# A change to a kernel

A Trainium2 kernel in raw Bass. Each change is traced through the code before it is run; then its result is given, and at the end why.

## The inputs

From the reference program:

~~~python
D_MODEL = 1024
BATCH = 1
SEQ = 256
DEPTH = 2
N_HEADS = 8
QK_NOPE_DIM = 128
QK_ROPE_DIM = 64
QK_DIM = QK_NOPE_DIM + QK_ROPE_DIM
V_HEAD_DIM = 128
Q_LORA_RANK = 384
KV_LORA_RANK = 256
ROPE_THETA = 10000.0
Q_BLOCK = 128
POOL_WINDOWS = (2, 4, 8, 16)
N_POOL_GROUPS = 4
POOL_GROUP_DIM = 128
POOL_DIM = N_POOL_GROUPS * POOL_GROUP_DIM
N_BRANCHES = 2
IN_DIM = POOL_DIM + Q_LORA_RANK + KV_LORA_RANK + QK_ROPE_DIM + N_BRANCHES * D_MODEL
SPLIT_POINTS = (POOL_DIM,
                POOL_DIM + Q_LORA_RANK,
                POOL_DIM + Q_LORA_RANK + KV_LORA_RANK,
                POOL_DIM + Q_LORA_RANK + KV_LORA_RANK + QK_ROPE_DIM)
D_FF = 2816
NORM_EPS = 1e-6
kernel_name = "macaron_gated_pool_mla_trunk"
_drawn_inputs = setup_inputs
def setup_inputs(seed: int = 0) -> dict:
    key = jax.random.key(seed)
    ks = jax.random.split(key, 24)
    f32 = jnp.float32
    def w(k, shape, fan_in):
        return jax.random.normal(k, shape, f32) * (fan_in ** -0.5)
    def gain(k, shape):
        return 1.0 + 0.02 * jax.random.normal(k, shape, f32)
    L, D = DEPTH, D_MODEL
    offsets = jax.random.randint(ks[1], (BATCH, 1), 0, 4096, dtype=jnp.int32)
    positions = offsets + jnp.arange(SEQ, dtype=jnp.int32)[None, :]
    return {
        "x": jax.random.normal(ks[0], (BATCH, SEQ, D), f32),
        "positions": positions,
        "norm_ffn1": gain(ks[2], (L, D)),
        "ffn1_up": w(ks[3], (L, D, 2 * D_FF), D),
        "ffn1_down": w(ks[4], (L, D_FF, D), D_FF),
        "norm_mix": gain(ks[5], (L, D)),
        "w_in": w(ks[6], (L, D, IN_DIM), D),
        "b_gate": 0.02 * jax.random.normal(ks[7], (L, N_BRANCHES * D), f32),
        "pool_maps": w(ks[8], (L, N_POOL_GROUPS, POOL_GROUP_DIM, POOL_GROUP_DIM), POOL_GROUP_DIM),
        "pool_scale": 1.0 + 0.1 * jax.random.normal(ks[9], (L, POOL_DIM), f32),
        "w_pool_proj": w(ks[10], (L, POOL_DIM, D), POOL_DIM),
        "q_latent_norm": gain(ks[11], (L, Q_LORA_RANK)),
        "w_uq": w(ks[12], (L, Q_LORA_RANK, N_HEADS * QK_DIM), Q_LORA_RANK),
        "kv_latent_norm": gain(ks[13], (L, KV_LORA_RANK)),
        "w_ukv": w(ks[14], (L, KV_LORA_RANK, N_HEADS * (QK_NOPE_DIM + V_HEAD_DIM)), KV_LORA_RANK),
        "w_attn_proj": w(ks[15], (L, N_HEADS * V_HEAD_DIM, D), N_HEADS * V_HEAD_DIM),
        "w_out": w(ks[16], (L, D, D), D),
        "norm_ffn2": gain(ks[17], (L, D)),
        "ffn2_up": w(ks[18], (L, D, 2 * D_FF), D),
        "ffn2_down": w(ks[19], (L, D_FF, D), D_FF),
        "final_norm": gain(ks[20], (D,)),
    }
def setup_inputs(seed=0):
    import zlib
    import numpy as np
    out = dict(_drawn_inputs(seed))
    spreads = {}
    factors = {'norm_ffn1': 4.667,
     'norm_mix': 4.07,
     'b_gate': 8.0,
     'q_latent_norm': 8.0,
     'kv_latent_norm': 8.0,
     'norm_ffn2': 5.67,
     'final_norm': 2.956}
    for name, (base, spread) in spreads.items():
        noise = np.random.default_rng([zlib.crc32(name.encode()), seed]).standard_normal(out[name].shape)
        drawn = base * np.exp(spread * noise) if base else spread * noise
        out[name] = __import__('jax').numpy.asarray(drawn.astype(out[name].dtype))
    for name, factor in factors.items():
        out[name] = (out[name] * factor).astype(out[name].dtype)
    return out
~~~

## The kernel

This version passes the check below. Parts that the changes do not touch are left out, as marked.

~~~python
import numpy as np
from contextlib import ExitStack
import concourse.bass as bass
from concourse import mybir
F32 = mybir.dt.float32
F32R = mybir.dt.float32r
I32 = mybir.dt.int32
ACT = mybir.ActivationFunctionType
ALU = mybir.AluOpType
AX = mybir.AxisListType
P = 128
S, D, DEPTH = 256, 1024, 2
TB = S // P
KD = D // P
HEADS, NOPE, ROPE, VD = 8, 128, 64, 128
QK = NOPE + ROPE
QR, KVR = 384, 256
WINDOWS = (2, 4, 8, 16)
PG = len(WINDOWS)
# ... lines 20 to 22 left out
EPS = 1e-6
THETA = 10000.0
SCALE = float(QK) ** -0.5
MASKED = -1e30
CH = 256
# ... lines 28 to 33 stand in the diff
C_POOL, C_Q, C_KV, C_GATE = 0, POOL, POOL + QR, POOL + QR + KVR + ROPE
KVW = KVR + ROPE
FFN_GROUPS = 3 * NCH
M_Q, M_KV, M_POOL, M_G0, M_G1, M_G2, M_MAPS, M_G3 = 0, 2, 4, 6, 8, 10, 12, 13
# ... lines 38 to 41 left out
MIX_GROUPS = M_WO + 4
MIX0 = FFN_GROUPS
FFN2_0 = FFN_GROUPS + MIX_GROUPS
GROUPS = 2 * FFN_GROUPS + MIX_GROUPS
# ... lines 46 to 55 left out
NORM_T_BANK = ((6, 7), (0, 2))
MERGE_T_BANK = ((6, 7), (3, 1))
def shape_constants():
    ident = np.eye(P, dtype=np.float32)
# ... lines 60 to 69 left out
    half = ROPE // 2
    freq = np.float32(THETA) ** (-np.arange(0, ROPE, 2, dtype=np.float32) / np.float32(ROPE))
    freq = freq.astype(np.float32)
    quarter = np.float32(np.pi / 2)
# ... lines 74 to 85 left out
class Event:
    def __init__(self, sem, per_layer, first=0):
        self.sem, self.per_layer, self.first = sem, per_layer, first
    def upto(self, layer, n):
        return layer * self.per_layer + (n + self.first)
def trunk(nc, x_in, positions, gains, ffn1_up, ffn1_down, w_in, b_gate, pool_maps, pool_scale,
          w_pool_proj, q_latent_norm, w_uq, kv_latent_norm, w_ukv, w_attn_proj, w_out,
          ffn2_up, ffn2_down, c_ident, c_causal, c_window, c_inv_count, c_rotary, out):
    with ExitStack() as ctx:
        def sb(name, shape, dt=F32):
            return ctx.enter_context(nc.sbuf_tensor(name, shape, dt))
        def sem(name):
            return ctx.enter_context(nc.semaphore(name))
        def event(name, per_layer, first=0):
            return Event(sem(name), per_layer, first)
        x = sb("x", [P, TB, D])
        xs = sb("xs", [P, TB, D])
        raw = sb("raw", [P, RING, GROUP])
        w_hi = sb("w_hi", [P, RING, GROUP], F32R)
        w_lo = sb("w_lo", [P, RING, GROUP], F32R)
        xT = sb("xT", [P, 2, KD, S], F32R)
        pair1 = sb("pair1", [P, 2, KD, S], F32R)
        small_T = sb("small_T", [P, 2, 4 * S], F32R)
# ... lines 109 to 114 left out
        ident = sb("ident", [P, P])
# ... lines 116 to 118 left out
        gain = sb("gain", [P, D])
# ... lines 120 to 123 left out
        stat = sb("stat", [P, 32])
        psum = ctx.enter_context(nc.psum_tensor("psum", [P, 8, N512], F32))
# ... lines 126 to 141 left out
        NSQ, NMS, NRS = 0, 2, 4
        LSQ, LMS, LRS = 6, 10, 14
        SMX, SNM, SSUM, SINV = 18, 22, 26, 28
        stat2 = sb("stat2", [P, 2, 16])
        half_neg, neg_one = sb("half_neg", [P, 2]), sb("neg_one", [P, 4])
# ... lines 147 to 154 left out
        causal_f = turns[:, 0:P]
        window_f = gates[:, 1, 2 * S:8 * S]
        square_junk = scores[:, :, :].rearrange("p a n -> p (a n)")[:, 0:D]
# ... lines 158 to 173 stand in the diff
        normed = [event(f"normed{h}", 3 * TB, TB) for h in range(2)]
        norm_tr = event("norm_tr", 3 * QUARTERS, QUARTERS)
        norm_hi = event("norm_hi", 3 * QUARTERS, QUARTERS)
        norm_lo = event("norm_lo", 3 * QUARTERS, QUARTERS)
        sq_done = event("sq_done", 3 * TB)
        ms_done = event("ms_done", 3 * TB)
        rstd_done = event("rstd_done", 3 * TB)
        gu_done = event("gu_done", 2 * NCH)
# ... lines 182 to 186 left out
        y_done = event("y_done", 3 + 2 + 3)
# ... lines 188 to 209 left out
        ups, downs = (ffn1_up, ffn2_up), (ffn1_down, ffn2_down)
        def blk(t):
            return slice(t * P, (t + 1) * P)
        def flat(v, i):
            return v[:, i].rearrange("p a n -> p (a n)")
        def products(eng, L, ev, i, t, g):
            if t == 0:
                eng.wait_ge(ev.sem, ev.upto(L, i + 1))
            else:
                eng.wait_ge(w_used.sem, w_used.upto(L, g + 1))
        def quarter(s, h, t):
            return QUARTERS * (s - 1) + TB * h + t + 1
        def normed_count(s, t):
            return TB * (s - 1) + t + 1
        def half(h):
            return slice(h * N512, (h + 1) * N512)
        def part_count(p, part):
            return PART_ORDER.index((p, part)) + 1
        def y_ready(eng, L, s, h, t):
            n = TB * h + t
            if s != 2:
                g = FFN_GROUPS if s == 1 else GROUPS
                if n == 3:
                    eng.wait_ge(w_used.sem, w_used.upto(L, g))
# ... lines 234 to 239 left out
        def tr_view(bank):
            return psum[:, bank, :].rearrange("p (k n) -> p k n", k=4)
# ... lines 242 to 273 left out
        def split_pieces(m):
# ... lines 275 to 284 left out
            def src(a, b):
# ... lines 286 to 293 left out
        def _(sp):
            def load(L, q, r, src, dst=None):
# ... lines 296 to 298 left out
                sp.wait_ge(w_lo_done.sem, w_lo_done.upto(L, RING * q + r + 1 - RING))
                sp.sem_inc(loads_begun, 1)
                sp.dma_start(dst, src).then_inc(raw_landed[r], 16)
            def load_up(L, f, q, r, j, a):
                src = ups[f][L, a * 4 * P:(a + 1) * 4 * P, :].rearrange("(k p) (u n) -> p k u n", p=P, u=2)
                dst = raw[:, r, :].rearrange("p (k u n) -> p k u n", k=4, u=2)
                load(L, q, r, src[:, :, 0, bass.ds(j * CH, CH)], dst[:, :, 0, :])
# ... lines 306 to 330 stand in the diff
                return pool.dma_start(dst, src.to_broadcast(list(dst.shape))).then_inc(landed, 16)
# ... lines 332 to 338 stand in the diff
                    pool.dma_start(pos_col_i[:, :], positions.rearrange("b (t p) -> p (b t)", p=P)).then_inc(pos_landed, 16)
                pool.dma_start(causal_f, c_causal).then_inc(const_landed, 16)
                pool.dma_start(window_f, c_window).then_inc(const_landed, 16)
# ... lines 342 to 344 left out
            def rsqrt(dst, src, width, done):
                return pool.tensor_tensor(dst, src, half_neg[:, 0:width], ALU.pow).then_inc(done.sem, 1)
            def norm_rsqrt(L, s):
                for t in range(TB):
                    pool.wait_ge(ms_done.sem, ms_done.upto(L, TB * s + t + 1))
                    rsqrt(stat[:, NRS + t:NRS + t + 1], stat[:, NMS + t:NMS + t + 1], 1, rstd_done)
# ... lines 351 to 362 left out
            def rotary_angles():
# ... lines 364 to 371 left out
                pool.wait_ge(ident_landed, 16)
# ... lines 373 to 386 left out
            def normalise(L, p):
                row, st = scores[:, p % 2, :], stat2[:, p % 2, :]
                pool.wait_ge(exp_done.sem, exp_done.upto(L, p + 1))
                pool.tensor_tensor(st[:, 12:16], st[:, 8:12], neg_one[:, :], ALU.pow).then_inc(inv_done.sem, 1)
# ... lines 391 to 395 left out
            def gained(h, t):
                pool.tensor_tensor(xs[:, t, half(h)], x[:, t, half(h)], gain[:, half(h)],
                                   ALU.mult).then_inc(normed[h].sem, 1)
            def second_half(L, s):
                pool.wait_ge(gain_landed, (L * 3 + s) * 16)
                for t in range(TB):
                    pool.wait_ge(x_ready.sem, x_ready.upto(L, quarter(s, 1, t)))
                    gained(1, t)
            def next_gain(L, s):
                for h in range(2):
                    pool.wait_ge(normed[h].sem, normed[h].upto(L, normed_count(s, TB - 1)))
                broadcast(gain[:, :], gains[bass.ds(L * 3 + s + 1, 1), :], gain_landed)
            pool.wait_ge(exponent_set, 2)
            def rest(L):
# ... lines 410 to 417 left out
                for i in range(2):
                    pool.wait_ge(lat_ms.sem, lat_ms.upto(L, i + 1))
                    rs = stat[:, LRS + 2 * i:LRS + 2 * i + 2]
                    rsqrt(rs, stat[:, LMS + 2 * i:LMS + 2 * i + 2], 2, lat_rstd)
                    pool.wait_ge(lat_rstd.sem, lat_rstd.upto(L, i + 1))
                    pool.tensor_tensor(rs, rs, stat[:, NRS:NRS + TB], ALU.mult).then_inc(lat_scale.sem, 1)
                for p in range(PAIRS):
                    normalise(L, p)
# ... lines 426 to 455 stand in the diff
                else:
                    r = m - MIX_GROUPS
                    split(L, FFN2_0 // RING, r, None, UPS[r] + 1)
            def high(L, after, n, dst, src, done):
                act.wait_ge(after.sem, after.upto(L, n))
                act.activation(dst, src, ACT.Copy).then_inc(done.sem, 1)
            def squares(L, s):
                for t in range(TB):
                    act.wait_ge(x_ready.sem, x_ready.upto(L, quarter(s, 1, t)))
                    if t:
# ... lines 466 to 475 stand in the diff
                if isinstance(j, int) and j == 0:
                    act.wait_ge(rstd_done.sem, rstd_done.upto(L, 2 * TB * f + TB))
                for t in range(TB):
                    products(act, L, gu_done, f * NCH + j, t, gu_group(f, j))
                    act.activation(silu_sb[:, t, :], psum[:, GU_BANK + t, 0:CH], ACT.Silu,
                                   scale=rstd(t)).then_inc(silu_done.sem, 1)
            def hidden(L, f, j):
                high(L, hid_tr, f * NCH + j + 1, small_T[:, 0, hid_cols(j)], psum[:, TR_BANK, :], hid_hi)
            def ffn(L, f):
                q0 = f * FFN2_0 // RING
# ... lines 486 to 488 left out
                with nc.scalar.Fori(1, NCH - 1) as j:
# ... lines 490 to 493 left out
                    split(L, q0 + j + 1, 0, None, u0 + j + 2)
                j = NCH - 1
                split(L, q0 + j, 1, None, (f + 1) * UPS[1])
                hidden(L, f, j - 1)
                split(L, q0 + j, 2, None, u2 + UPS[2])
# ... lines 499 to 504 stand in the diff
                    src = psum[:, 2 + part, :]
                    if part == QRO:
                        high(L, rope_done, p + 1, flat(pair(p, part), 0), src, part_hi)
                        continue
                    if part == VV and p >= 2:
                        act.wait_ge(pv_done.sem, pv_done.upto(L, p - 1))
                    part_products(act, L, p, part)
                    act.activation(flat(pair(p, part), 0), src, ACT.Copy).then_inc(part_hi.sem, 1)
            def softmax(L, p):
# ... lines 514 to 516 left out
                for i, (cols, bank) in enumerate(zip(ROWS, (6, 6, 7, 7))):
                    n = cols.stop - cols.start
                    src = psum[:, bank, (i % 2) * n:(i % 2 + 1) * n]
# ... lines 520 to 531 left out
            def latent_squares(L, i):
                done, m, bank, dst, n = ((q_done, M_Q, 4, qlat_s, QR), (kv_done, M_KV, 2, kvlat_s, KVR))[i]
                for t in range(TB):
                    products(act, L, done, 0, t, MIX0 + m + 1)
                    act.wait_ge(rstd_done.sem, rstd_done.upto(L, TB + t + 1))
                    c = LSQ + 2 * i + t
                    act.activation(dst[:, t, 0:n], psum[:, bank + t, 0:n], ACT.Square, scale=rstd(t),
                                   accum_out=stat[:, c:c + 1]).then_inc(lat_sq.sem, 1)
# ... lines 540 to 543 left out
            def mixer(L):
# ... lines 545 to 551 left out
                for t in range(TB):
                    products(act, L, xp_done, 0, t, MIX0 + M_POOL + 1)
                    act.activation(xpt[:, 0, t, :], psum[:, 6 + t, :], ACT.Copy, scale=rstd(t)).then_inc(xp_hi.sem, 1)
# ... lines 555 to 615 left out
                split_mix(L, 33)
                split_mix(L, 34)
                norm(L, 2, 0)
            def merge_norm(L, h):
# ... lines 620 to 637 stand in the diff
                norm(L, 1, 0)
                split_mix(L, 2)
                norm(L, 1, 1)
                squares(L, 1)
                mixer(L)
                split(L, FFN2_0 // RING, 2, None, UPS[2] + 1)
                norm(L, 2, 1)
# ... lines 645 to 651 stand in the diff
                return dve.scalar_tensor_tensor(out=dst, in0=a, scalar=c, in1=b, op0=ALU.mult, op1=ALU.add)
            def times(dst, a, b):
                return dve.tensor_tensor(dst, a, b, ALU.mult)
            def minus(dst, a, b):
                return dve.tensor_tensor(dst, a, b, ALU.subtract)
            def split(L, q, r, m=None):
                dve.wait_ge(w_hi_done.sem, w_hi_done.upto(L, RING * q + r + 1))
                for dst, src in split_pieces(m):
                    last = minus(dst(w_lo[:, r, :]), src(raw[:, r, :]), dst(w_hi[:, r, :].bitcast(F32)))
                last.then_inc(w_lo_done.sem, 1)
# ... lines 662 to 666 left out
            def low(L, high_done, n, dst, src, hi, done):
                dve.wait_ge(high_done.sem, high_done.upto(L, n))
                minus(dst, src, hi.bitcast(F32)).then_inc(done.sem, 1)
            def update(L, s, h, t):
                y_ready(dve, L, s, h, t)
                bank = 2 * t + h
                mul_add(x[:, t, half(h)], psum[:, bank, :], 1.0 if s == 2 else 0.5,
                        x[:, t, half(h)]).then_inc(x_ready.sem, 1)
                if h == 0:
                    dve.wait_ge(x_ready.sem, x_ready.upto(L, quarter(s, h, t)))
                    gained(t)
            def gained(t):
                times(xs[:, t, half(0)], x[:, t, half(0)], gain[:, half(0)]).then_inc(normed[0].sem, 1)
            def mean_squares(L, s):
                for t in range(TB):
                    dve.wait_ge(sq_done.sem, sq_done.upto(L, TB * s + t + 1))
                    dve.tensor_scalar(stat[:, NMS + t:NMS + t + 1], stat[:, NSQ + t:NSQ + t + 1], 1.0 / D, EPS,
                                      ALU.mult, ALU.add).then_inc(ms_done.sem, 1)
            def norm_low(L, s, h, t):
                low(L, norm_hi, quarter(s, h, t), xT[:, 1, 4 * h:4 * h + 4, blk(t)],
                    tr_view(NORM_T_BANK[h][t]), xT[:, 0, 4 * h:4 * h + 4, blk(t)], norm_lo)
            def rstd(t):
                return stat[:, NRS + t:NRS + t + 1]
            def into_mixer(L):
                dve.wait_ge(gain_landed, (L * 3 + 1) * 16)
# ... lines 692 to 695 left out
                norm_low(L, 1, 0, 1)
                update(L, 1, 1, 1)
                split_mix(L, 1)
                norm_low(L, 1, 1, 0)
# ... lines 700 to 705 stand in the diff
                update(L, 2, 0, 1)
                split_mix(L, 33)
                split_mix(L, 34)
                norm_low(L, 2, 0, 0)
# ... lines 710 to 716 left out
            def hidden_product(L, f, j):
                for t in range(TB):
                    n = (f * NCH + j) * TB + t + 1
                    dve.wait_ge(silu_done.sem, silu_done.upto(L, n))
                    dve.scalar_tensor_tensor(out=act_sb[:, t, :], in0=psum[:, GU_BANK + t, CH:2 * CH], scalar=rstd(t),
                                             in1=silu_sb[:, t, :], op0=ALU.mult, op1=ALU.mult).then_inc(act_done.sem, 1)
# ... lines 723 to 725 left out
            def ffn(L, f):
                q0 = f * FFN2_0 // RING
# ... lines 728 to 735 left out
                j = NCH - 1
                split(L, q0 + j, 1)
                hidden(L, f, j - 1)
                split(L, q0 + j, 2)
# ... lines 740 to 745 stand in the diff
                    g = gates[:, t, c * N512:(c + 1) * N512]
                    dve.wait_ge(bias_landed, (L + 1) * 16 * TB)
                    products(dve, L, gate_done, c, t, MIX0 + (M_G0, M_G1, M_G2, M_G3)[c] + 1)
                    mul_add(g, psum[:, t, :], rstd(t), g).then_inc(gate_biased.sem, 1)
            def latent_norm(L, i):
                bank, dst, n, g0 = ((4, qlat_s, QR, 0), (2, kvlat_s, KVR, QR))[i]
# ... lines 752 to 759 left out
            def latent_mean_squares(L, i):
                n = (QR, KVR)[i]
                dve.wait_ge(lat_sq.sem, lat_sq.upto(L, 2 * i + 2))
                dve.tensor_scalar(stat[:, LMS + 2 * i:LMS + 2 * i + 2], stat[:, LSQ + 2 * i:LSQ + 2 * i + 2],
                                  1.0 / n, EPS, ALU.mult, ALU.add).then_inc(lat_ms.sem, 1)
            def rotate_key(L):
# ... lines 766 to 776 left out
                for i in range(2):
                    dve.tensor_tensor(kvlat_s[:, :, KVR + i * ROPE:KVR + (i + 1) * ROPE], rot_a, rot_b,
                                      ALU.add).then_inc(krot_step.sem, 1)
# ... lines 780 to 784 left out
            def pool_scale_rows(L, i):
                products(dve, L, pool_done, 0, i, MIX0 + M_MAPS)
                src = banks(6)
# ... lines 788 to 792 left out
                else:
                    scale = pscale[:, bass.ds(L, 1), :].rearrange("p l g -> p (l g)")
# ... lines 795 to 801 left out
            def operands(L, p, which):
                for part in which:
                    src = psum[:, 2 + part, :]
# ... lines 805 to 838 left out
            def mixer(L):
# ... lines 840 to 915 left out
                merge_low(L, 0, 1)
                gate_b(L, 1)
                merge_low(L, 1, 0)
# ... lines 919 to 954 stand in the diff
                nc.tensor.matmul(dst, a_hi, b_hi, start=first, stop=False)
                nc.tensor.matmul(dst, a_hi, b_lo, start=False, stop=False)
                return nc.tensor.matmul(dst, a_lo, b_hi, start=False, stop=last)
            def wait(ev, L, n):
                pe.wait_ge(ev.sem, ev.upto(L, n))
            def weights(L, q, r):
                wait(w_lo_done, L, RING * q + r + 1)
                return w_hi[:, r, :], w_lo[:, r, :]
            def mix_weights(L, m):
                return weights(L, (MIX0 + m) // RING, m % RING)
            def tiles(dst, src, count, done=None):
                for k in range(count):
                    last = nc.tensor.transpose(dst[:, k * P:(k + 1) * P], src[:, k * P:(k + 1) * P], ident[:, :])
                if done is not None:
                    last.then_inc(done.sem, 1)
                return last
            def turn_norm(L, s, h, t):
                wait(normed[h], L, normed_count(s, t))
                tiles(psum[:, NORM_T_BANK[h][t], :], xs[:, t, half(h)], 4, norm_tr)
# ... lines 974 to 987 stand in the diff
                                      first=(a == 0 and k == 0), last=(a == halves - 1 and k == 3))
# ... lines 989 to 1004 stand in the diff
                    for k in range(KCH):
                        last = nc.tensor.transpose(psum[:, TR_BANK, k * S + t * P:k * S + (t + 1) * P],
                                                   act_sb[:, t, k * P:(k + 1) * P], ident[:, :])
                last.then_inc(hid_tr.sem, 1)
            def down(L, f, q, r, j, between=None):
                hi, lo = weights(L, q, r)
# ... lines 1011 to 1017 stand in the diff
                    for k in range(KCH):
                        cols = slice(k * D + n * N512, k * D + (n + 1) * N512)
                        tile = slice(at + k * S + t * P, at + k * S + (t + 1) * P)
                        last = passes(psum[:, 2 * t + n, :], small_T[:, 0, tile], small_T[:, 1, tile],
                                      hi[:, cols], lo[:, cols], first=(first and k == 0),
                                      last=(final and k == KCH - 1))
                    if final and i < 3:
                        last.then_inc(y_done.sem, 1)
                last.then_inc(w_used.sem, 1)
# ... lines 1027 to 1038 stand in the diff
                    w = weights(L, q0 + j - 1, 2)
                    project(w, N512, gu, 0, xT, 2,
                            before=lambda t: wait(act_done, L, (f * NCH + j - 1) * TB + t + 1))
                    turn_hidden(L, f, j - 1)
# ... lines 1043 to 1047 left out
                def turn_next(i):
                    if i == 3:
                        turn_norm(L, 2 * f + 1, 0, 0)
                chunk(1)
# ... lines 1052 to 1059 stand in the diff
            def pair_queries(L, p):
                hi, lo = mix_weights(L, M_PAIR + 2 * p)
                for part, tile0 in ((QN, 0), (QRO, 2)):
                    free(L, p, part)
# ... lines 1064 to 1070 left out
                last.then_inc(w_used.sem, 1)
            def pair_keys(L, p):
# ... lines 1073 to 1088 left out
                last.then_inc(w_used.sem, 1)
            def pair_scores(L, p):
                wait(part_lo, L, part_count(p, KN))
                if p:
                    wait(exp_done, L, p)
                else:
                    wait(pool_scaled, L, 2)
# ... lines 1096 to 1105 left out
            def turn_probs(L, p):
                wait(prob_done, L, p + 1)
                if p:
                    wait(o_lo, L, p)
# ... lines 1110 to 1116 left out
            def pair_values(L, p):
                wait(prob_lo, L, p + 1)
                wait(part_lo, L, part_count(p, VV))
                v = pair(p, VV)
                for i in range(2):
# ... lines 1122 to 1124 left out
                    late = slice(2 * S + i * P, 2 * S + (i + 1) * P)
# ... lines 1126 to 1128 left out
            def latent(L, i):
                bank, src = ((4, qlat_s), (2, kvlat_s))[i]
# ... lines 1131 to 1135 left out
            def window_sums(L):
                wait(xp_lo, L, TB)
                for g in range(PG):
                    dst = psum[:, 6 + g // 2, (g % 2) * S:(g % 2 + 1) * S]
                    c = slice(g * P, (g + 1) * P)
                    early, late = window[:, g * S:(g + 1) * S], window[:, PG * S + g * P:PG * S + (g + 1) * P]
# ... lines 1142 to 1160 left out
            def mixer(L):
# ... lines 1162 to 1170 left out
                wait(rotary_ready, L, 1)
# ... lines 1172 to 1175 left out
                wait(lat_lo, L, 2 * TB)
# ... lines 1177 to 1183 left out
                wait(gate_biased, L, 4 * TB)
# ... lines 1185 to 1192 left out
                wait(part_lo, L, part_count(3, QRO))
                wait(pool_lo, L, 2)
# ... lines 1195 to 1198 left out
                wait(part_lo, L, part_count(3, VV))
# ... lines 1200 to 1202 left out
                wait(a_gated, L, TB)
                wait(o_lo, L, 2)
# ... lines 1205 to 1207 left out
                wait(a_gated, L, 2 * TB)
                project(w, N512, (4, 5), 0, oT, 2)
                w = mix_weights(L, M_AP + 2)
                wait(o_lo, L, PAIRS)
                project(w, N512, (2, 3), 1, oT, 2, b_done)
                project(mix_weights(L, M_AP + 3), N512, (4, 5), 1, oT, 2, b_done,
                        before=lambda t: turn_merged(L, 0, 0) if t else None)
                turn_merged(L, 0, 1)
                def merged_first(t):
                    if t:
                        turn_merged(L, 1, 0)
                    wait(mrg_lo, L, t + 1)
# ... lines 1220 to 1223 left out
                project(w, N512, (0, 2), 1, xT, 2, y_done, before=lambda t: wait(mrg_lo, L, TB + t + 1))
                project(mix_weights(L, M_WO + 2), N512, (1, 3), 0, xT, 2)
                project(mix_weights(L, M_WO + 3), N512, (1, 3), 1, xT, 2, y_done,
# ... lines 1227 to 1236 stand in the diff
_CONSTANTS = ("c_ident", "c_causal", "c_window", "c_inv_count", "c_rotary")
_INS = ("ffn1_up", "ffn1_down", "w_in", "b_gate", "pool_maps", "pool_scale", "w_pool_proj", "q_latent_norm",
        "w_uq", "kv_latent_norm", "w_ukv", "w_attn_proj", "w_out", "ffn2_up", "ffn2_down")
# ... lines 1240 to 1254 left out
~~~

## The check

Each version is built for the chip and then run in the instruction-level simulator with its race detector on. The run must end, and the outputs must be finite and agree with the reference within bounds. A version can fail by a data race, a semaphore race, a deadlock, NaN or inf, wrong values, a read of memory that it has not written, or a refusal by the build. The simulator fills memory that was never written with NaN and refuses most reads of bytes that still belong to an earlier tile.

## Change 1, to the kernel above

~~~diff
--- before.py
+++ after.py
@@ -28,6 +28,7 @@
 NCH = FF // CH
 KCH = CH // P
 GROUP = 2048
+WARM = 12
 RING = 3
 N512 = 512
 PAIRS = HEADS // 2
@@ -158,16 +159,20 @@
         ROWS = (slice(0, S), slice(S, 2 * S), slice(2 * S, 2 * S + P), slice(2 * S + P, 3 * S))
         loads_begun = sem("loads_begun")
         raw_landed = [sem(f"raw_landed{i}") for i in range(RING)]
-        x_landed = [sem(f"x_landed{t}") for t in range(TB)]
-        ident_landed, gain0_landed = sem("ident_landed"), sem("gain0_landed")
+        first_landed = [[sem(f"first_landed{a}{k}") for k in range(4)] for a in range(2)]
+        x_landed = [[sem(f"x_landed{h}{t}") for t in range(TB)] for h in range(2)]
+        ident_landed, gain0_landed = sem("ident_landed"), [sem(f"gain0_landed{h}") for h in range(2)]
+        warm_set = sem("warm_set")
+        first_hi, first_lo = sem("first_hi"), sem("first_lo")
+        final_x, final_sq, final_part = sem("final_x"), sem("final_sq"), sem("final_part")
+        final_ms, final_rstd, final_gained = sem("final_ms"), sem("final_rstd"), sem("final_gained")
         const_landed, out_landed = sem("const_landed"), sem("out_landed")
         gain_landed, latg_landed, bias_landed = sem("gain_landed"), sem("latg_landed"), sem("bias_landed")
         w_hi_done = event("w_hi_done", GROUPS)
         w_lo_done = event("w_lo_done", GROUPS, RING)
-        w_lo_half = event("w_lo_half", 1)
         w_used = event("w_used", GROUPS, RING)
         exponent_set, pos_landed = sem("exponent_set"), sem("pos_landed")
-        out_rows = sem("out_rows")
+        out_rows = [sem(f"out_rows{h}") for h in range(2)]
         rot_step, rotary_ready = sem("rot_step"), event("rotary_ready", 1)
         QUARTERS = 2 * TB
         x_ready = event("x_ready", 3 * QUARTERS, QUARTERS)
@@ -306,25 +311,36 @@
                 sp.dma_start(dst[:, :, 1, :], src[:, :, 1, bass.ds(j * CH, CH)]).then_inc(raw_landed[r], 16)
             def load_down(L, f, q, r, j):
                 load(L, q, r, downs[f][L, bass.ds(j * CH, CH), :].rearrange("(k p) n -> p k n", p=P))
+            def load_first(a):
+                src = ups[0][0, a * 4 * P:(a + 1) * 4 * P, :].rearrange("(k p) (u n) -> p k u n", p=P, u=2)
+                dst = raw[:, a, :].rearrange("p (k u n) -> p k u n", k=4, u=2)
+                for k in range(4):
+                    sp.dma_start(dst[:, k], src[:, k, :, 0:CH]).then_inc(first_landed[a][k], 16)
             def ffn(L, f):
                 q0 = f * FFN2_0 // RING
-                load_up(L, f, q0, 0, 0, 0)
-                load_up(L, f, q0, 1, 0, 1)
+                if L == 0 and f == 0:
+                    load_first(0)
+                    load_first(1)
+                else:
+                    load_up(L, f, q0, 0, 0, 0)
+                    load_up(L, f, q0, 1, 0, 1)
                 with nc.sync.Fori(1, NCH) as j:
                     load_up(L, f, q0 + j - 1, 2, j, 0)
                     load_up(L, f, q0 + j, 0, j, 1)
                     load_down(L, f, q0 + j, 1, j - 1)
                 load_down(L, f, q0 + NCH - 1, 2, NCH - 1)
-            with nc.sync.Fori(0, DEPTH) as L:
+            sp.dma_start(ident[:, :], c_ident).then_inc(ident_landed, 16)
+            for L in range(DEPTH):
                 ffn(L, 0)
                 for m in range(MIX_GROUPS):
                     load(L, (MIX0 + m) // RING, m % RING, mix_source(m, L))
                 ffn(L, 1)
             out_v = out.rearrange("b (t p) d -> p (b t) d", p=P)
             for t in range(TB):
-                sp.wait_ge(out_rows, t + 1)
-                sp.dma_start(out_v[:, t], xs[:, t, :]).then_inc(out_landed, 16)
-            sp.wait_ge(out_landed, 16 * TB)
+                for h in range(2):
+                    sp.wait_ge(out_rows[h], t + 1)
+                    sp.dma_start(out_v[:, t, half(h)], xs[:, t, half(h)]).then_inc(out_landed, 16)
+            sp.wait_ge(out_landed, 16 * TB * 2)
         @block.gpsimd
         def _(pool):
             def broadcast(dst, src, landed):
@@ -332,7 +348,7 @@
             pool.memset(half_neg[:, :], -0.5).then_inc(exponent_set, 1)
             pool.memset(neg_one[:, :], -1.0).then_inc(exponent_set, 1)
             def load_tables():
-                pool.wait_ge(raw_landed[1], 32)
+                pool.wait_ge(first_landed[1][3], 16)
                 pool.dma_start(rotary, c_rotary).then_inc(pos_landed, 16)
                 pool.dma_start(pos_row_i, positions[0:1, :].to_broadcast([P, S])).then_inc(pos_landed, 16)
                 with nc.allow_non_contiguous_dma(reason="256 positions"):
@@ -426,30 +442,47 @@
                 second_half(L, 2)
                 next_gain(L, 2)
                 norm_rsqrt(L, 2)
-                second_half(L, 3)
-            pool.wait_ge(gain0_landed, 16)
+            def last_rows():
+                for t in range(TB):
+                    pool.wait_ge(final_ms, t + 1)
+                    pool.tensor_tensor(stat[:, NRS + t:NRS + t + 1], stat[:, NMS + t:NMS + t + 1], half_neg[:, 0:1],
+                                       ALU.pow).then_inc(final_rstd, 1)
+                    if t == 0:
+                        pool.wait_ge(final_x, 3)
+                        pool.tensor_tensor(xs[:, 1, half(0)], x[:, 1, half(0)], gain[:, half(0)],
+                                           ALU.mult).then_inc(final_gained, 1)
+            pool.wait_ge(gain0_landed[0], 16)
+            pool.wait_ge(x_landed[0][1], 16)
+            gained(0, 1)
+            pool.wait_ge(gain0_landed[1], 16)
             for t in range(TB):
-                pool.wait_ge(x_landed[t], 16)
-                gained(0, t)
+                pool.wait_ge(x_landed[1][t], 16)
+                gained(1, t)
             pool.sem_inc(x_ready.sem, QUARTERS)
-            for t in range(TB):
-                gained(1, t)
             load_tables()
             norm_rsqrt(0, 0)
             rotary_angles()
             assert step[0] == ROT_STEPS, step[0]
-            with nc.gpsimd.Fori(0, DEPTH) as L:
+            for L in range(DEPTH):
                 rest(L)
-                norm_rsqrt(L, 3)
+                if L < DEPTH - 1:
+                    second_half(L, 3)
+                    norm_rsqrt(L, 3)
+                else:
+                    last_rows()
         @block.scalar
         def _(act):
             def split(L, q, r, m=None, twos=0):
                 per_layer = GROUPS // RING + 2 * UPS[r]
-                act.wait_ge(raw_landed[r], (L * per_layer + q + 1 + twos) * 16)
+                act.wait_ge(raw_landed[r], (L * per_layer + q + 1 + twos - (2 if r < 2 else 0)) * 16)
                 act.wait_ge(w_used.sem, w_used.upto(L, RING * q + r + 1 - RING))
                 for dst, src in split_pieces(m):
                     last = act.activation(dst(w_hi[:, r, :]), src(raw[:, r, :]), ACT.Copy)
                 last.then_inc(w_hi_done.sem, 1)
+            def first_split(a, k):
+                act.wait_ge(first_landed[a][k], 16)
+                piece = slice(k * N512, (k + 1) * N512)
+                act.activation(w_hi[:, a, piece], raw[:, a, piece], ACT.Copy).then_inc(first_hi, 1)
             def split_mix(L, m):
                 if m < MIX_GROUPS:
                     split(L, (MIX0 + m) // RING, m % RING, m, UPS[m % RING])
@@ -466,10 +499,12 @@
                         act.wait_ge(sq_done.sem, sq_done.upto(L, TB * s + t))
                     act.activation(square_junk, x[:, t, :], ACT.Square,
                                    accum_out=stat[:, NSQ + t:NSQ + t + 1]).then_inc(sq_done.sem, 1)
+            def norm_one(L, s, h, t):
+                high(L, norm_tr, quarter(s, h, t), xT[:, 0, 4 * h:4 * h + 4, blk(t)],
+                     tr_view(NORM_T_BANK[h][t]), norm_hi)
             def norm(L, s, h):
                 for t in range(TB):
-                    high(L, norm_tr, quarter(s, h, t), xT[:, 0, 4 * h:4 * h + 4, blk(t)],
-                         tr_view(NORM_T_BANK[h][t]), norm_hi)
+                    norm_one(L, s, h, t)
             def rstd(t):
                 return stat[:, NRS + t:NRS + t + 1]
             def silu(L, f, j):
@@ -499,6 +534,8 @@
                 silu(L, f, j)
                 if f == 0:
                     split_mix(L, 0)
+                elif L < DEPTH - 1:
+                    split(L + 1, 0, 0, None, 1)
                 hidden(L, f, j)
             def operands(L, p, which):
                 for part in which:
@@ -620,18 +657,30 @@
                 for t in range(TB):
                     high(L, mrg_tr, TB * h + t + 1, xT[:, 0, 4 * h:4 * h + 4, blk(t)],
                          tr_view(MERGE_T_BANK[h][t]), mrg_hi)
-            act.dma_start(ident[:, :], c_ident).then_inc(ident_landed, 16)
-            act.dma_start(x[:, 0, :], x_in[0, blk(0), :]).then_inc(x_landed[0], 16)
-            act.dma_start(gain[:, :], gains[0:1, :].to_broadcast([P, D])).then_inc(gain0_landed, 16)
-            act.dma_start(x[:, 1, :], x_in[0, blk(1), :]).then_inc(x_landed[1], 16)
+            for h in range(2):
+                act.dma_start(x[:, 0, half(h)], x_in[0, blk(0), half(h)]).then_inc(x_landed[h][0], 16)
+                act.dma_start(gain[:, half(h)], gains[0:1, half(h)].to_broadcast([P, N512])).then_inc(gain0_landed[h], 16)
+                act.dma_start(x[:, 1, half(h)], x_in[0, blk(1), half(h)]).then_inc(x_landed[h][1], 16)
             act.wait_ge(exponent_set, 1)
             act.activation(table_junk[:, :], half_neg[:, 0:1], ACT.Silu)
-            with nc.scalar.Fori(0, DEPTH) as L:
-                split(L, 0, 0, None, 1)
-                norm(L, 0, 0)
-                split(L, 0, 1, None, 1)
+            for L in range(DEPTH):
+                if L == 0:
+                    first_split(0, 0)
+                    norm_one(L, 0, 0, 0)
+                    first_split(0, 1)
+                    norm_one(L, 0, 0, 1)
+                    first_split(0, 2)
+                    first_split(0, 3)
+                    norm_one(L, 0, 1, 0)
+                    first_split(1, 0)
+                    norm_one(L, 0, 1, 1)
+                    for k in range(1, 4):
+                        first_split(1, k)
+                else:
+                    split(L, 0, 1, None, 1)
+                    norm(L, 0, 0)
+                    norm(L, 0, 1)
                 squares(L, 0)
-                norm(L, 0, 1)
                 split(L, 0, 2, None, 1)
                 ffn(L, 0)
                 split_mix(L, 1)
@@ -645,7 +694,16 @@
                 squares(L, 2)
                 act.activation(table_junk[:, :], half_neg[:, 0:1], ACT.Silu)
                 ffn(L, 1)
-            squares(DEPTH, 0)
+            for t in range(TB):
+                for h in range(2):
+                    act.wait_ge(final_x, 2 * t + h + 1)
+                    if t or h:
+                        act.wait_ge(final_sq, 2 * t + h)
+                    act.activation(square_junk[:, half(h)], x[:, t, half(h)], ACT.Square,
+                                   accum_out=stat[:, NSQ + 2 * t + h:NSQ + 2 * t + h + 1]).then_inc(final_sq, 1)
+            act.wait_ge(final_rstd, TB)
+            act.wait_ge(final_gained, 1)
+            act.activation(xs[:, 1, half(0)], xs[:, 1, half(0)], ACT.Copy, scale=rstd(1)).then_inc(out_rows[0], 1)
         @block.vector
         def _(dve):
             def mul_add(dst, a, c, b):
@@ -700,6 +758,74 @@
                 norm_low(L, 1, 1, 1)
                 split_mix(L, 2)
                 mean_squares(L, 1)
+            def into_ffn1(L):
+                dve.wait_ge(gain_landed, L * 3 * 16)
+                update(L - 1, 3, 0, 0)
+                update(L - 1, 3, 0, 1)
+                norm_low(L, 0, 0, 0)
+                update(L - 1, 3, 1, 0)
+                norm_low(L, 0, 0, 1)
+                update(L - 1, 3, 1, 1)
+                split(L, 0, 1)
+                norm_low(L, 0, 1, 0)
+                norm_low(L, 0, 1, 1)
+                mean_squares(L, 0)
+                split(L, 0, 2)
+            def first_split(a, k):
+                dve.wait_ge(first_hi, 4 * a + k + 1)
+                piece = slice(k * N512, (k + 1) * N512)
+                last = minus(w_lo[:, a, piece], raw[:, a, piece], w_hi[:, a, piece].bitcast(F32))
+                if k < 3:
+                    last.then_inc(first_lo, 1)
+                else:
+                    last.then_inc(w_lo_done.sem, 1)
+            def begin():
+                dve.memset(small_T[:, 0, 0:5 * P].bitcast(F32), 0.0).then_inc(warm_set, 1)
+                dve.sem_inc(w_lo_done.sem, RING)
+                dve.wait_ge(gain0_landed[0], 16)
+                dve.wait_ge(x_landed[0][0], 16)
+                gained(0)
+                first_split(0, 0)
+                norm_low(0, 0, 0, 0)
+                first_split(0, 1)
+                norm_low(0, 0, 0, 1)
+                first_split(0, 2)
+                first_split(0, 3)
+                norm_low(0, 0, 1, 0)
+                first_split(1, 0)
+                norm_low(0, 0, 1, 1)
+                for k in range(1, 4):
+                    first_split(1, k)
+                mean_squares(0, 0)
+                split(0, 0, 2)
+            def last_rows():
+                dve.wait_ge(gain_landed, DEPTH * 3 * 16)
+                for t in range(TB):
+                    for h in range(2):
+                        n = 2 * t + h
+                        if n < 3:
+                            dve.wait_ge(y_done.sem, y_done.upto(DEPTH - 1, 5 + n + 1))
+                        else:
+                            dve.wait_ge(w_used.sem, w_used.upto(DEPTH - 1, GROUPS))
+                        mul_add(x[:, t, half(h)], psum[:, 2 * t + h, :], 0.5, x[:, t, half(h)]).then_inc(final_x, 1)
+                    if t == 0:
+                        final_mean(0)
+                for h in range(2):
+                    final_scale(0, h)
+                    if h == 0:
+                        final_mean(1)
+                final_scale(1, 1)
+            def final_mean(t):
+                part, ms = stat[:, LMS + t:LMS + t + 1], stat[:, NMS + t:NMS + t + 1]
+                dve.wait_ge(final_sq, 2 * t + 2)
+                dve.tensor_scalar(part, stat[:, NSQ + 2 * t:NSQ + 2 * t + 1], 1.0 / D, EPS,
+                                  ALU.mult, ALU.add).then_inc(final_part, 1)
+                dve.wait_ge(final_part, t + 1)
+                mul_add(ms, stat[:, NSQ + 2 * t + 1:NSQ + 2 * t + 2], 1.0 / D, part).then_inc(final_ms, 1)
+            def final_scale(t, h):
+                dve.wait_ge(final_rstd, t + 1)
+                dve.scalar_tensor_tensor(out=xs[:, t, half(h)], in0=x[:, t, half(h)], scalar=rstd(t),
+                                         in1=gain[:, half(h)], op0=ALU.mult, op1=ALU.mult).then_inc(out_rows[h], 1)
             def into_ffn2(L):
                 dve.wait_ge(gain_landed, (L * 3 + 2) * 16)
                 update(L, 2, 0, 0)
@@ -740,6 +866,8 @@
                 hidden_product(L, f, j)
                 if f == 0:
                     split_mix(L, 0)
+                elif L < DEPTH - 1:
+                    split(L + 1, 0, 0)
                 hidden(L, f, j)
             def gate(L, c):
                 for t in range(TB):
@@ -919,36 +1047,17 @@
                 split_mix(L, 31)
                 merge_low(L, 1, 1)
                 split_mix(L, 32)
-            dve.sem_inc(w_lo_done.sem, 1)
-            dve.wait_ge(x_landed[0], 16)
-            dve.sem_inc(w_lo_done.sem, RING - 1)
-            with nc.vector.Fori(0, DEPTH) as L:
-                dve.wait_ge(w_hi_done.sem, w_hi_done.upto(L, 1))
-                early, late = slice(0, GROUP // 2), slice(GROUP // 2, GROUP)
-                minus(w_lo[:, 0, early], raw[:, 0, early], w_hi[:, 0, early].bitcast(F32)).then_inc(w_lo_half.sem, 1)
-                norm_low(L, 0, 0, 0)
-                minus(w_lo[:, 0, late], raw[:, 0, late], w_hi[:, 0, late].bitcast(F32)).then_inc(w_lo_done.sem, 1)
-                norm_low(L, 0, 0, 1)
-                split(L, 0, 1)
-                mean_squares(L, 0)
-                norm_low(L, 0, 1, 0)
-                norm_low(L, 0, 1, 1)
-                split(L, 0, 2)
+            for L in range(DEPTH):
+                if L == 0:
+                    begin()
+                else:
+                    into_ffn1(L)
                 ffn(L, 0)
                 into_mixer(L)
                 mixer(L)
                 into_ffn2(L)
                 ffn(L, 1)
-                dve.wait_ge(gain_landed, (L * 3 + 3) * 16)
-                for h in range(2):
-                    for t in range(TB):
-                        update(L, 3, h, t)
-            mean_squares(DEPTH, 0)
-            dve.wait_ge(normed[1].sem, normed[1].upto(DEPTH, normed_count(0, TB - 1)))
-            dve.wait_ge(norm_tr.sem, norm_tr.upto(DEPTH, quarter(0, 0, TB - 1)))
-            for t in range(TB):
-                dve.wait_ge(rstd_done.sem, rstd_done.upto(DEPTH, t + 1))
-                dve.tensor_scalar(xs[:, t, :], xs[:, t, :], rstd(t), None, ALU.mult).then_inc(out_rows, 1)
+            last_rows()
         @block.tensor
         def _(pe):
             def passes(dst, a_hi, a_lo, b_hi, b_lo, first, last):
@@ -974,14 +1083,14 @@
             def turn_merged(L, h, t):
                 wait(merged, L, TB * h + t + 1)
                 tiles(psum[:, MERGE_T_BANK[h][t], :], xs[:, t, half(h)], 4, mrg_tr)
-            def project(w, width, bank, a, stat_T, halves, done=None, before=None, halfway=None):
+            def project(w, width, bank, a, stat_T, halves, done=None, before=None, piece=None):
                 hi, lo = w
                 for t in range(TB):
                     if before is not None:
                         before(t)
                     for k in range(4):
-                        if halfway is not None and t == 0 and k == 2:
-                            halfway()
+                        if piece is not None and t == 0:
+                            piece(k)
                         cols = slice(k * width, (k + 1) * width)
                         last = passes(psum[:, bank[t], 0:width], stat_T[:, 0, 4 * a + k, blk(t)],
                                       stat_T[:, 1, 4 * a + k, blk(t)], hi[:, cols], lo[:, cols],
@@ -989,16 +1098,16 @@
                     if t == 0 and done is not None:
                         last.then_inc(done.sem, 1)
                 last.then_inc(w_used.sem, 1)
-            def first_product(L, s, w0, w1, width, bank, done, halfway=None):
+            def first_product(L, s, w0, w1, width, bank, done, piece=(None, None)):
                 def first_half(t):
                     if t == 1:
                         turn_norm(L, s, 1, 0)
                     wait(norm_lo, L, quarter(s, 0, t))
                 w = w0()
-                project(w, width, bank, 0, xT, 2, before=first_half, halfway=halfway)
+                project(w, width, bank, 0, xT, 2, before=first_half, piece=piece[0])
                 turn_norm(L, s, 1, 1)
                 w = w1()
-                project(w, width, bank, 1, xT, 2, done, before=lambda t: wait(norm_lo, L, quarter(s, 1, t)))
+                project(w, width, bank, 1, xT, 2, done, before=lambda t: wait(norm_lo, L, quarter(s, 1, t)), piece=piece[1])
             def turn_hidden(L, f, j):
                 for t in range(TB):
                     wait(act_done, L, (f * NCH + j) * TB + t + 1)
@@ -1011,7 +1120,7 @@
                 at = hid_cols(j).start
                 wait(hid_lo, L, f * NCH + j + 1)
                 first, final = isinstance(j, int) and j == 0, isinstance(j, int) and j == NCH - 1
-                order = [(t, n) for n in range(2) for t in range(TB)] if final else [(t, n) for t in range(TB) for n in range(2)]
+                order = [(t, n) for n in range(2) for t in range(TB)] if final and not (f and L == DEPTH - 1) else [(t, n) for t in range(TB) for n in range(2)]
                 for i, (t, n) in enumerate(order):
                     if i and between is not None:
                         between(i)
@@ -1027,12 +1136,18 @@
             def ffn(L, f):
                 q0 = f * FFN2_0 // RING
                 gu = (GU_BANK, GU_BANK + 1)
-                if f == 0:
-                    def first_weights():
-                        wait(w_lo_half, L, 1)
-                        return w_hi[:, 0, :], w_lo[:, 0, :]
-                    first_product(L, 0, first_weights, lambda: weights(L, 0, 1), N512, gu, gu_done,
-                                  halfway=lambda: weights(L, 0, 0))
+                if f == 0 and L == 0:
+                    def first_piece(a):
+                        def ready(k):
+                            if k < 3:
+                                pe.wait_ge(first_lo, 3 * a + k + 1)
+                            else:
+                                wait(w_lo_done, 0, a + 1)
+                        return ready
+                    first_product(L, 0, lambda: (w_hi[:, 0, :], w_lo[:, 0, :]), lambda: (w_hi[:, 1, :], w_lo[:, 1, :]),
+                                  N512, gu, gu_done, piece=(first_piece(0), first_piece(1)))
+                elif f == 0:
+                    first_product(L, 0, lambda: weights(L, 0, 0), lambda: weights(L, 0, 1), N512, gu, gu_done)
                 else:
                     first_product(L, 2, lambda: weights(L, q0, 0), lambda: weights(L, q0, 1), N512, gu, gu_done)
                 def chunk(j, between=None):
@@ -1052,8 +1167,11 @@
                 with nc.tensor.Fori(2, NCH - 1) as j:
                     chunk(j)
                 chunk(NCH - 1, turn_last)
-                down(L, f, q0 + NCH - 1, 2, NCH - 1, turn_next)
-                turn_norm(L, 2 * f + 1, 0, 1)
+                if f and L == DEPTH - 1:
+                    down(L, f, q0 + NCH - 1, 2, NCH - 1)
+                else:
+                    down(L, f, q0 + NCH - 1, 2, NCH - 1, turn_next)
+                    turn_norm(L, 2 * f + 1, 0, 1)
             def free(L, p, part):
                 if p:
                     wait(part_lo, L, part_count(p - 1, part))
@@ -1227,10 +1345,13 @@
                         before=lambda t: turn_norm(L, 2, 0, 0) if t else None)
                 turn_norm(L, 2, 0, 1)
             pe.sem_inc(w_used.sem, RING)
+            pe.wait_ge(warm_set, 1)
+            for _ in range(WARM):
+                nc.tensor.matmul(psum[:, 3, :], small_T[:, 0, 0:P], small_T[:, 0, P:5 * P], start=True, stop=True)
             pe.wait_ge(ident_landed, 16)
             for t in range(TB):
                 turn_norm(0, 0, 0, t)
-            with nc.tensor.Fori(0, DEPTH) as L:
+            for L in range(DEPTH):
                 ffn(L, 0)
                 mixer(L)
                 ffn(L, 1)
~~~

### Trace

1. The hunks, in order.
 - Constants: `WARM = 12`.
 - Semaphores: new `first_landed`, `x_landed[h][t]`, `gain0_landed[h]`, `warm_set`, `first_hi`, `first_lo`, the `final_*` set and `out_rows[h]`. `w_lo_half` goes.
 - Sync queue: `load_first` fills `raw` slots 0 and 1 in eight DMAs. `ident` is loaded here, `L` becomes a Python loop, and the output goes by halves.
 - Pool: `load_tables` waits on `first_landed[1][3]`. The start runs `gained(0, 1)` and then `gained(1, t)`. `last_rows` is new.
 - Scalar: `split` subtracts 2 for r < 2. New are `first_split`, `norm_one`, half-row loads of `x` and `gain`, an early `split(L + 1, 0, 0, None, 1)` and the final squares.
 - Vector: `into_ffn1`, `begin`, `last_rows`, `final_mean`, `final_scale`.
 - Tensor: per-piece waits, a changed `down` order in the last layer, and 12 warm matmuls into PSUM bank 3.

2. Do the landing counts still agree? `load_up` adds 32 to `raw_landed[r]`. The first group of slots 0 and 1 now adds nothing there, so each later total is two DMAs lower. `split` asks for `L * per_layer + q + 1 + twos - 2` when r < 2. For `split(1, 0, 0, None, 1)` that is per_layer + 0 + 1 + 1 - 2 = per_layer. Layer 0 gives per_layer - 2 and the next `load_up` gives 2, so they agree. For r = 2 nothing is subtracted and `load_up` still feeds slot 2. `load_first` also skips `sp.sem_inc(loads_begun, 1)`. No printed line waits on that semaphore, so nothing follows from it.

3. Is the first slot reuse safe? `begin` does `dve.sem_inc(w_lo_done.sem, RING)`, giving 3. The load of slot 2 asks for 2 + 1 - 3 + 3 = 3 and goes. The next load of slot 0 asks for 4, which is the k = 3 `minus` of a = 0. The tensor engine waits `first_lo` at 3a + k + 1, so 1, 2, 3 and then 4, 5, 6, and `w_lo_done` at a + 1 + 3 for k = 3. Only Vector increments either of them, in its queue order. These counts close.

4. Does the warm-up read unwritten bytes? `dve.memset(small_T[:, 0, 0:5 * P]...)` writes 640 of 1024 columns, `warm_set` follows it, and the matmuls read columns 0:128 and 128:640. The 512 fp32 outputs fill one bank. Later use of bank 3 is by tensor writes with `start` set. This closes.

5. Who increments `normed[0]` at the start? The old code had one writer, Pool, in order t = 0, 1. The new code has two.
 - Vector: `dve.wait_ge(gain0_landed[0], 16)`, `dve.wait_ge(x_landed[0][0], 16)`, `gained(0)`. This writes `xs[:, 0, half(0)]` and does `then_inc(normed[0].sem, 1)`.
 - Pool: `pool.wait_ge(gain0_landed[0], 16)`, `pool.wait_ge(x_landed[0][1], 16)`, `gained(0, 1)`. This writes `xs[:, 1, half(0)]` and also does `.then_inc(normed[h].sem, 1)` with h = 0.

6. What does the tensor engine ask for? `turn_norm(0, 0, 0, 0)` waits `normed[0]` at `normed_count(0, 0)` = 2·(0 - 1) + 0 + 1 = -1. With first = TB = 2 the threshold is 1. For t = 1 it is 2. So the first wait passes on one increment, and the transposes then read `xs[:, 0, half(0)]`, which only Vector writes.

7. Is Vector's increment forced to come before Pool's? Both need `gain0_landed[0]`. Past that, one needs `x_landed[0][0]` and the other `x_landed[0][1]`. The scalar queue issues the t = 0 load first, but the Trainium skill's DMA page says completion is not FIFO per issuing engine. Vector also has a memset ahead of `gained(0)`. Pool waits for no event of Vector before `gained(0, 1)`, and Vector waits for none of Pool. `pe.wait_ge(warm_set, 1)` covers only the memset. Nothing orders the two increments, so the wait for 1 can be met by either. If Pool's lands first, the transposes may read `xs` row block 0 unwritten. The suspicion stands.

8. Does `x_ready` hide a similar gap? Pool's `sem_inc` by 4 follows waits for `x_landed[0][1]`, `[1][0]` and `[1][1]`, not `[0][0]`. The squares of t = 0 read `x[:, 0, :]`. Scalar reaches them after both halves of the norm, whose chain passes through `normed[0]` at 2 and so through Vector's read of that half. This closes.

9. The end: does `out_rows[0]`, also with two incrementers, have the same fault? Vector's `final_scale(0, 0)` precedes `final_mean(1)`, which gives `final_ms` = 2, then `final_rstd` = 2, then Scalar's copy. The first increment is therefore Vector's, since the Vector queue is strict FIFO by the PSUM page. This closes, in contrast to step 7.

10. The `stat` columns at the end: NSQ = 0, NMS = 2, NRS = 4. Scalar's squares write `NSQ + 2 * t + h`, columns 0, 1, 2, 3. `final_mean(0)` writes its mean into NMS + 0 = column 2 and increments `final_ms`, after which Pool reads column 2 for the power. Scalar's square of t = 1, h = 0 writes the same column 2 after `final_x` ≥ 3 and `final_sq` ≥ 2. `final_x` = 3 comes from Vector's third `mul_add`, which does not wait for Pool. No wait joins Pool's read of column 2 to Scalar's overwrite. That is a data race on SBUF, and late Pool timing would also give a wrong rstd for row block 0.

11. `final_mean(1)` reads columns 2 and 3 after `final_sq` ≥ 4 and writes column 3 in place, which is harmless. `part` is in LMS + t = 10, 11, no longer in use.

12. The last layer's `down` order is (0,0), (0,1), (1,0), (1,1) with banks 2t + n. `last_rows` waits `y_done` at 6, 7, 8 and then `w_used`, so the order matches. `turn_next` is skipped there, so no transpose of a missing layer is issued.

13. Weighing: two faults are found. The `normed[0]` wait for 1, open to unordered increments from Vector and Pool, stands in the first instructions of the kernel on every schedule. The column 2 race is at the very end. The first is a semaphore race in form, and its effect on `xs` could also be reported as a data race. The forecast is a semaphore race at the first `turn_norm`, with the `stat` column 2 data race behind it.

Verdict before the run: it fails with a semaphore race (chance of passing: 4 in 100).

### Result

The version failed with a semaphore race.

~~~text
SemaphoreRace: Pool (I-535) increments semaphore 143:normed0 from 1 to 2 and is not ordered after PE (I-2657)'s wait for it >= 1, which can be met by DVE (I-1700) (incremented it to 1) and also by this update: on hardware the wait may pass after either.
~~~

## Trying a fix

Step 7 found it: Vector's I-1700 and Pool's I-535 both raise normed0, unordered. Pool must wait for Vector's count. Two more faults are mended: step 10's `stat` column 2, and `w_hi_done`, left two short because `first_split` increments only `first_hi`.

~~~diff
--- before.py
+++ after.py
@@ -454,4 +454,5 @@
             pool.wait_ge(gain0_landed[0], 16)
             pool.wait_ge(x_landed[0][1], 16)
+            pool.wait_ge(normed[0].sem, normed[0].upto(0, normed_count(0, 0)))
             gained(0, 1)
             pool.wait_ge(gain0_landed[1], 16)
@@ -677,4 +678,5 @@
                     for k in range(1, 4):
                         first_split(1, k)
+                    act.sem_inc(w_hi_done.sem, 2)
                 else:
                     split(L, 0, 1, None, 1)
@@ -701,5 +703,5 @@
                         act.wait_ge(final_sq, 2 * t + h)
                     act.activation(square_junk[:, half(h)], x[:, t, half(h)], ACT.Square,
-                                   accum_out=stat[:, NSQ + 2 * t + h:NSQ + 2 * t + h + 1]).then_inc(final_sq, 1)
+                                   accum_out=stat[:, LSQ + 2 * t + h:LSQ + 2 * t + h + 1]).then_inc(final_sq, 1)
             act.wait_ge(final_rstd, TB)
             act.wait_ge(final_gained, 1)
@@ -819,8 +821,8 @@
                 part, ms = stat[:, LMS + t:LMS + t + 1], stat[:, NMS + t:NMS + t + 1]
                 dve.wait_ge(final_sq, 2 * t + 2)
-                dve.tensor_scalar(part, stat[:, NSQ + 2 * t:NSQ + 2 * t + 1], 1.0 / D, EPS,
+                dve.tensor_scalar(part, stat[:, LSQ + 2 * t:LSQ + 2 * t + 1], 1.0 / D, EPS,
                                   ALU.mult, ALU.add).then_inc(final_part, 1)
                 dve.wait_ge(final_part, t + 1)
-                mul_add(ms, stat[:, NSQ + 2 * t + 1:NSQ + 2 * t + 2], 1.0 / D, part).then_inc(final_ms, 1)
+                mul_add(ms, stat[:, LSQ + 2 * t + 1:LSQ + 2 * t + 2], 1.0 / D, part).then_inc(final_ms, 1)
             def final_scale(t, h):
                 dve.wait_ge(final_rstd, t + 1)
~~~

Pool's increment now follows the one that the wait for 1 counts, and Vector never waits for Pool there, so no cycle arises. Adding 2 to `w_hi_done` makes slot 2's first split give 3, as Vector asks. The final squares move to columns 6 to 9, clear of `NMS`, `NRS` and `part`. The main risk is a left-out use of `loads_begun` or `w_hi_done`, or another order fault hidden behind this early stop. Chance of passing: 77 in 100.

The patched version passed the check.

The run confirms the patched version as a whole: no race, deadlock or wrong value. It does not prove the `w_hi_done` and `stat` hunks singly, and it was not run on a chip. The patch cures the fault. Pool's `gained(0, 1)` gives up its overlap with Vector's `gained(0)`. `act.sem_inc(w_hi_done.sem, 2)` stands for no finished split, but the first printed wait, 3, needs slot 2's split as well.

## Why change 1 failed

Deciding rule, behind the message: an increment that a wait does not count, and that could meet it in place of a counted one, must be ordered after that wait, or after the increments that the wait counts. In the earlier passing kernel Pool alone issued `gained(0, t)`, for t = 0 and then 1, so a count of 1 meant row block 0.

Two more rules apply, though no run reported their faults. A semaphore must receive every increment that its waits count on: the old whole splits of slots 0 and 1 raised `w_hi_done`. A column that one engine still has to read must not be overwritten by another without a wait: before, the squares wrote only NSQ + 0 and NSQ + 1, below NMS.

A chip could compute wrong values if Pool finished first: the transposes could read `xs[:, 0, half(0)]` before Vector wrote it. Vector has a memset ahead of `gained(0)`, and Pool waits for no event of Vector before `gained(0, 1)`, so that order is possible; not run.

The trace in hindsight. Steps 5 to 7 decided it. Step 3 counts only `first_lo` and `w_lo_done` and leaves out `w_hi_done`. `first_split` raises `first_hi` eight times and `w_hi_done` not at all, while Vector's `split(0, 0, 2)` waits `w_hi_done` for 3; the count stays two short, so a later wait cannot be met (not run). The patched version adds the two increments. Step 10's race on `stat` column 2 (NSQ + 2 = NMS + 0) was not reported by the failing run; the patched version moves the sums to LSQ, columns 6 to 9, and lacks it. Step 9 holds: its `out_rows[0]` stays in the patched version, which passed.

To carry over. When work that increments one semaphore is divided between two engines, check each wait below the full count: it is sound only if every increment that it does not count, and that could meet it in place of a counted one, is ordered after it, or after the increments that it counts. When a split is cut into pieces, also recount every semaphore the old whole split raised.
